# A change to a kernel

A Trainium2 kernel in raw Bass. Each change is traced through the code before it is run; then its result is given, and at the end why.

## The inputs

From the reference program:

~~~python
D_MODEL = 1024
BATCH = 1
SEQ = 256
DEPTH = 2
HEAD_DIM = 64
RET_HEADS = 4
RET_DK = 64
RET_DV = 128
DIL_HEADS = 4
SB_HEADS = 4
MIX_WIDTH = RET_HEADS * RET_DV + DIL_HEADS * HEAD_DIM + SB_HEADS * HEAD_DIM
IN_SIZES = (RET_HEADS * RET_DK, RET_HEADS * RET_DK, RET_HEADS * RET_DV, RET_HEADS * RET_DV,
            DIL_HEADS * HEAD_DIM, DIL_HEADS * HEAD_DIM, DIL_HEADS * HEAD_DIM,
            SB_HEADS * HEAD_DIM, SB_HEADS * HEAD_DIM, SB_HEADS * HEAD_DIM)
IN_WIDTH = sum(IN_SIZES)
D_FF = 2816
BLOCK = 128
RET_CHUNK = 128
WINDOWS = (128, 512, 2048)
DILATIONS = (1, 4, 16)
ROPE_THETA = 10000.0
ALPHA = (2.0 * DEPTH) ** 0.25
BETA = (8.0 * DEPTH) ** -0.25
LN_EPS = 1e-5
GN_EPS = 1e-6
FFN_RES = 0.5
N_MOD = 9
GRID_W = 64
CTX_LEN = 256
N_Q_HEADS = 8
N_KV_HEADS = 2
ATTN_WIDTH = N_Q_HEADS * HEAD_DIM
KV_WIDTH = N_KV_HEADS * HEAD_DIM
Q_BLOCK = 128
POOL_WINDOWS = (2, 4, 8, 16)
N_POOL_GROUPS = 4
POOL_GROUP_DIM = 128
CONV_WIDTH = D_MODEL
CONV_K = 3
def setup_inputs(seed=0):
    out = dict(first_inputs(seed))
    for name, value in second_inputs(seed + 1).items():
        if name != "x":
            out[name + "_2"] = value
    return out
def setup_inputs(seed=0):
    import zlib
    import numpy as np
    out = dict(_drawn_inputs(seed))
    spreads = {}
    factors = {'b_ada': 5.326,
     'ctx_2': 8.0,
     'c_ctx_2': 5.193,
     'b_mod_2': 8.0,
     'q_norm_g_2': 8.0,
     'k_norm_g_2': 8.0,
     'pool_scale_2': 8.0}
    for name, (base, spread) in spreads.items():
        noise = np.random.default_rng([zlib.crc32(name.encode()), seed]).standard_normal(out[name].shape)
        drawn = base * np.exp(spread * noise) if base else spread * noise
        out[name] = __import__('jax').numpy.asarray(drawn.astype(out[name].dtype))
    for name, factor in factors.items():
        out[name] = (out[name] * factor).astype(out[name].dtype)
    return out
~~~

## The kernel

This version passes the check below. Parts that the changes do not touch are left out, as marked.

~~~python
from contextlib import ExitStack
import numpy as np
import concourse.bass as bass
from concourse import mybir
F32 = mybir.dt.float32
R32 = mybir.dt.float32r
ALU = mybir.AluOpType
ACT = mybir.ActivationFunctionType
AX_X = mybir.AxisListType.X
P = 128
S = 256
TT = S // P
D = 1024
KC = D // P
FF = 2816
TILES = FF // P
STEP = 2 * P
PAIRS = (TILES - 2) // 4
LAYERS = 2
HD = 64
# ... lines 21 to 30 left out
RQ, RK, RV, RG, DQ, DK, DV, SQ, SK, SV = 0, 256, 512, 1024, 1536, 1792, 2048, 2304, 2560, 2816
RET, DIL, STB = 0, 1, 2
# ... lines 33 to 36 left out
FIRST_JOBS = 2
JOBS_LAYER = 3 * PAIRS
assert FIRST_JOBS + LAYERS * JOBS_LAYER == JOBS
# ... lines 40 to 47 stand in the diff
class Steps:
    def __init__(self, sem, names):
        self.s, self.names, self.next = sem, list(names), 0
    def at(self, name, inst=0):
        return inst * len(self.names) + self.names.index(name) + 1
    def sig(self, name):
        assert self.names[self.next] == name, (self.names[self.next], name)
        self.next = (self.next + 1) % len(self.names)
        return self.s
def stack_constants():
# ... lines 58 to 89 left out
    row, col = np.repeat(np.arange(S // 64), 64).astype(f32), np.tile(np.arange(64), S // 64).astype(f32)
# ... lines 91 to 103 left out
def build(nc, A, out):
    with ExitStack() as ctx:
# ... lines 106 to 109 left out
        def steps(name, names):
            return Steps(sem(name), names)
# ... lines 112 to 118 left out
        W = sb("W", [P, SLOTS, 2048])
        tmp = sb("tmp", [P, TT, D])
# ... lines 121 to 123 left out
        uT = sb("uT", [P, KC, S])
        y_tok = tmp
        first_mod = [W_mod[:, 0, :], W_mod[:, 1, :]] + [W[:, s, :] for s in (6, 7, 3, 4, 5)] + [W_mod[:, 0, :]]
        gate_row = sb("gate_row", [P, D])
        gain_row = sb("gain_row", [P, D])
        att_0 = sb("att_0", [P, D])
        mod_acc = sb("mod_acc", [P, D])
        mod_bias = sb("mod_bias", [P, 256])
        mod_out = sb("mod_out", [P, 256])
        first_row = [mod_out, mod_acc[:, 0:256]]
# ... lines 134 to 140 stand in the diff
        scale_c = sb("scale_c", [P, KC])
        u_scale = sb("u_scale", [P, KC])
# ... lines 143 to 154 left out
        psum = ctx.enter_context(nc.psum_tensor("psum", [P, 8, 512], F32))
        def part(of, at, *shape):
            n = int(np.prod(shape))
            v = of[:, at:at + n]
            names = "abcd"[:len(shape)]
            if len(shape) > 1:
                v = v.rearrange(f"p ({' '.join(names)}) -> p {' '.join(names)}", **dict(zip(names[:-1], shape)))
            return v
# ... lines 163 to 165 left out
        silu_g = part(att_0, 0, 2, S)
# ... lines 167 to 173 left out
        h_hi = part(parts, 16384, 2, S)
        h_lo = part(parts, 16896, 2, S)
# ... lines 176 to 185 stand in the diff
        prob = carve(3584, 2, 512)
        probT = carve(4608, 2, 512)
        ctx_uT = carve(5632, KC, S)
        squares = carve(5632, TT, 12 * HD)
        pooledT = part(att_0, 0, 4, S)
# ... lines 191 to 231 left out
        pe_mod = sem("mod_acc_summed")
        cond_made = sem("conditions")
        cond_set = sem("cond_now_set")
        mod_taken = sem("mod_taken")
# ... lines 236 to 260 left out
        qm_clean = sem("qm_zeroed_again")
        tr_pe = sem("turned_banks")
# ... lines 263 to 276 stand in the diff
                             for n in range(16)], [])
                      + ["yT0", "yT1", "out"])
        m2_act = steps("mix2_act", P2 + ["grp0", "grp1", "rms", "kT", "q"]
                       + ["e0"] + sum([([f"e{n + 1}"] if n < 15 else []) + [f"PT{n}"] for n in range(16)], []) + ["yT0"])
        m2_dve = steps("mix2_dve", ["pool0", "pool1", "sq", "rope", "q"] + [f"max{n}" for n in range(16)]
                       + ["y", "yT1"])
        cv_pe = steps("conv_pe", [f"f{fb}" for fb in range(KC)] + ["out"])
# ... lines 284 to 296 left out
        before = {}
# ... lines 298 to 308 left out
        def _(sp):
            def mod_bias_row(job, first=False):
                if not first:
                    sp.wait_ge(mod_taken, job)
                sp.dma_start(mod_bias[0:97:32, :], A["mod_b"][ds(job, 1), :].rearrange("a (h n) -> (a h) n", h=4)
                             ).then_inc(bias_landed, 16)
            def mix_bias_row(job, n):
                sp.wait_ge(mod_taken, job - 1 if n else job)
# ... lines 317 to 320 left out
            def mod_chunk(job, c, row=None):
                sp.wait_ge(mod_freed[c % 2], 2 * job + c // 2)
                if c == 3:
                    if row is None:
                        mod_bias_row(job)
                    else:
                        mix_bias_row(job, row)
                sp.dma_start(part(W_mod[:, c % 2, :], 0, 2, D), chunk_of(job, c)).then_inc(mod_landed[c % 2], 16)
            for job in range(FIRST_JOBS):
                for c in range(4):
                    b = 4 * job + c
                    if b == 7:
                        mod_bias_row(1)
                        sp.wait_ge(mod_freed[0], 1)
                    sp.dma_start(part(first_mod[b], 0, 2, D), chunk_of(job, c)).then_inc(first_landed[b], 16)
                    if b == 0:
                        sp.wait_ge(zeroed, 1)
                        mod_bias_row(0, True)
            sp.dma_start(x_tok[:, :, :], A["x"].rearrange("(t p) d -> p t d", p=P)).then_inc(s_x, 16)
            def step_weights(l, k, parity, j, used, between=lambda: None):
                names = ("ffn1_w_gate", "ffn1_w_up", "ffn1_w_down") if k == 0 else ("ffn2_w_gate", "ffn2_w_up", "ffn2_w_down")
                b = 3 * ((parity + k) % 2)
                sp.wait_ge(lo_gu, used)
                for n in range(2):
                    src = A[names[n]][ds(l, 1), :, ds(j * STEP, STEP)]
# ... lines 346 to 348 left out
                sp.wait_ge(lo_d, used)
                src = A[names[2]][ds(l, 1), ds(j * STEP, STEP), :]
                sp.dma_start(part(W[:, b + 2, :], 0, 2, D), src.rearrange("a (k p) n -> p (a k) n", p=P)
                             ).then_inc(landed[b + 2], 16)
            def ffn_stream(l, k):
                base = 1 + l * (2 * TILES) + k * TILES
                step_weights(l, k, 0, 0, max(base - 2, 1))
# ... lines 356 to 361 stand in the diff
                        def chunk(c):
                            mod_chunk(l * JOBS_LAYER + i + (FIRST_JOBS + 2 * PAIRS * k), c)
                        step_weights(l, k, r + 1, i * 2 + (r + 1), base + i * 4 + 2 * r, lambda: chunk(2 * r))
                        chunk(2 * r + 1)
            for l in range(LAYERS):
                ffn_stream(l, 0)
                def mix_chunks(first, end):
                    for n in range(first, end):
                        mod_chunk(l * JOBS_LAYER + (FIRST_JOBS + PAIRS + n // 4), n % 4, n // 4)
                for u in range(MIX_USES):
                    s = MIX_S[u]
                    if u in MIX_CHUNKS:
                        mix_chunks(*MIX_CHUNKS[u])
                    if u < 2:
                        sp.wait_ge(pn_x, l * 6 + 2)
                    elif u < 6:
# ... lines 378 to 386 stand in the diff
                        r0 = 256 * (u - MIX_IN_USES)
                        src = A["w_out"][ds(l, 1), r0:r0 + 256, :]
                        dst = part(W[:, s, :], 0, 2, D)
                    sp.dma_start(dst, src.rearrange("a (k p) n -> p (a k) n", p=P)).then_inc(landed[s], 16)
                ffn_stream(l, 1)
            sp.wait_ge(m_pe.s, m_pe.at("out", LAYERS - 1))
            for g in (2, 0, 1, 3, 4):
                s = MIXIN_S[g]
                if g == 1:
                    sp.wait_ge(lo_gu, 1 + FFN_TILES)
                    sp.wait_ge(lo_d, 1 + FFN_TILES)
# ... lines 398 to 403 left out
            for g in range(4):
                if g == 3:
                    sp.wait_ge(pe_down, 1 + FFN_TILES)
# ... lines 407 to 418 left out
            def expert_stream(layer, first_wait):
                for s in first_wait:
                    sem_, n = first_wait[s]
                    sp.wait_ge(sem_, n)
                    expert_slot(layer, 0, s)
                with sp.Fori(1, EXPERTS) as e:
                    for s in range(SLOTS):
                        sp.wait_ge(e_pe.s, e_pe.at(slot_use(s), e + (EXPERTS * layer - 1)))
# ... lines 427 to 431 left out
            for u in range(12):
                sp.wait_ge(e_pe.s, e_pe.at(slot_use(u), EXPERTS - 1))
# ... lines 434 to 436 left out
            for s in range(4):
                sp.wait_ge(cv_pe.s, cv_pe.at(f"f{2 * (s // 3) + 1}"))
# ... lines 439 to 442 left out
            for t in range(TT):
                sp.wait_ge(pn_x, 2 + 2 * 9 + t + 1)
                sp.dma_start(out[P * t:P * t + P, :], x_tok[:, t, :]).then_inc(s_out, 16)
            sp.wait_ge(s_out, 16 * TT)
        @block.gpsimd
        def _(pool):
            pool.memset(mod_bias[:, :], 0.0).then_inc(zeroed, 1)
            pool.dma_start(cvec[:, 0, :, :], A["cvec"]).then_inc(s_cvec, 16)
            def columns(s, row, need=None):
# ... lines 452 to 456 left out
                for n, dst in enumerate((shift_c, scale_c)):
                    pool.dma_start(dst[:, :], mod_rows[ds(row + n, 1), :].rearrange("a (k p) -> p (a k)", p=P)
                                   ).then_inc(cols_landed, 16)
                if s:
                    for n, dst in (("ln_g", gain_c), ("ln_b", bias_c)):
                        pool.dma_start(dst[:, :], A[n][s - 1:s, :].rearrange("a (k p) -> p (a k)", p=P)).then_inc(cols_landed, 16)
            def gate(s, row, need=None):
                if need is not None:
# ... lines 465 to 470 stand in the diff
                    pool.wait_ge(x_biased, s - 1)
                pool.dma_start(gain_row[:, :], A["ln_g"][ds(s - 1, 1), :].to_broadcast([P, D])).then_inc(gain_landed, 16)
            def bias(s):
                pool.wait_ge(x_gained, s)
                pool.dma_start(gain_row[:, :], A["ln_b"][ds(s - 1, 1), :].to_broadcast([P, D])).then_inc(lnb_landed, 16)
            def set_cond(job, first=False):
                if not first:
# ... lines 478 to 482 left out
            for name in CONSTS:
                pool.dma_start(K[name][:], A[name]).then_inc(s_const, 16)
# ... lines 485 to 496 left out
            pool.dma_start(ctx_tok, A["ctx"].rearrange("(t p) d -> p t d", p=P)).then_inc(s_ctx, 16)
# ... lines 498 to 503 left out
            for n in CONSTS2:
                dst = {"pool": pool_c, "w_grp": w_grp, "rope2": rope2, "qk_gain": qk_gain, "p_scale": p_scale,
                       "w_router": w_router, "conv_w": conv_w, "slot_no": slot_no}[n]
                pool.dma_start(dst, A[n]).then_inc(s_const2, 16)
            pool.wait_ge(tr_pe, 4 * 9)
            pool.memset(qm[:, 4:8, :], 0.0).then_inc(qm_clean, 1)
            for s in range(6, 10):
                row = MOD2 + 3 * (s - 6)
# ... lines 512 to 518 left out
            pool.dma_start(bias_late, A["ln_b"][9:10, :].to_broadcast([P, D])).then_inc(lnb_late, 16)
        @block.tensor
        def _(pe):
            ident = K["ident"]
            def mod_quarter(job, done, c, bank=6, first=None):
                if c == 0:
                    if first is None:
                        pe.wait_ge(mod_taken, job)
                    pe.wait_ge(cond_set, done + 1)
                if first is None:
                    pe.wait_ge(mod_landed[c % 2], job * 32 + 16 * (c // 2 + 1 - 2 * FIRST_JOBS))
# ... lines 530 to 538 left out
            def mod_sum(job, bank=6, acc=mod_acc):
                pe.wait_ge(mod_freed[1], job * 2 + 2)
                pe.wait_ge(mod_taken, job)
                for q in range(4):
                    ins = pe.matmul(psum[32 * q:32 * q + 32, bank, 0:256], K["ones"][:, 0:32], acc[:, 256 * q:256 * q + 256],
                                    start=True, stop=True, skip_group_check=True)
                ins.then_inc(pe_mod, 1)
# ... lines 546 to 564 left out
            def turned(inst):
                if inst in UT_TURNS:
                    pe.wait_ge(tr_first, 1 + UT_TURNS.index(inst))
                pe.wait_ge(tr_act, inst + 2)
                pe.wait_ge(tr_dve, inst + 2)
            def ffn(l, k):
# ... lines 571 to 599 left out
                with pe.Fori(0, PAIRS) as i:
                    for t in range(1, 5):
                        gate_up(t + 1, i)
                        if t == 3:
                            mod_sum(l * JOBS_LAYER + i + (FIRST_JOBS + 2 * PAIRS * k))
# ... lines 605 to 611 stand in the diff
                        if tt == 0 and kc % 2 == 0:
                            at.append(slots(kc // 2))
                        w = part(W[:, at[kc // 2], :], 0, 2, D)
                        for h in range(2):
                            ins = pe.matmul(psum[:, 2 * tt + h, :], src[:, kc, P * tt:P * tt + P],
                                            w[:, kc % 2, 512 * h:512 * h + 512], start=(kc == 0), stop=(kc == KC - 1),
# ... lines 618 to 623 stand in the diff
                    s = MIX_S[u]
# ... lines 625 to 660 stand in the diff
                    kind, hb = ATT[b]
                    for hh in range(2):
                        q, k_ = qm[:, NH * kind + 2 * hb + hh, :], kT[:, 2 * kind + hb, :]
                        bk = psum[:, 4 + 2 * (b % 2) + hh, :]
                        if kind == DIL:
                            pe.matmul(bk[:, 0:P], q[:, 0:P], k_[:, 0:P], start=True, stop=True)
                            ins = pe.matmul(bk[:, P:3 * P], q[:, P:S], k_[:, :], start=True, stop=True)
                        else:
                            pe.matmul(bk[:, 0:S], k_[:, 0:P], q[:, :], start=True, stop=True)
                            ins = pe.matmul(bk[:, S:3 * P], k_[:, P:S], q[:, P:S], start=True, stop=True)
                    ins.then_inc(m_pe.sig(f"A{b}"), 1)
                def second(b):
                    kind, hb = ATT[b]
                    bk = psum[:, 4 + 2 * (b % 2):6 + 2 * (b % 2), :]
                    if kind == DIL:
                        pe.wait_ge(m_dve.s, m_dve.at(f"p{b}", l))
                        for hh in range(2):
                            for c in range(3):
                                ins = pe.transpose(bk[:, hh, P * c:P * c + P], att[b % 2][:, hh, P * c:P * c + P], ident[:, :])
                    else:
                        pe.wait_ge(m_dve.s, m_dve.at(f"lk{b}", l))
                        for hh in range(2):
                            lk = stb_z[:, hh, :]
                            pe.matmul(bk[:, hh, 0:3 * P], K["later"][:, :], lk, start=True, stop=False, skip_group_check=True)
                            ins = pe.matmul(bk[:, hh, P:S], K["ones"][:, :], lk[:, S:3 * P], start=False, stop=True,
                                            skip_group_check=True)
                    ins.then_inc(m_pe.sig(f"B{b}"), 1)
                def values(b):
                    kind, hb = ATT[b]
                    if kind == DIL:
                        pe.wait_ge(m_act.s, m_act.at(f"PT{b}", l))
                    elif kind == STB:
                        pe.wait_ge(m_dve.s, m_dve.at(f"am{b}", l))
                    else:
                        pe.wait_ge(m_dve.s, m_dve.at(f"r{b}", l))
                    for hh in range(2):
                        h, w = 2 * hb + hh, VW[kind]
                        pT = dil_pT[:, hh, :] if kind == DIL else att[b % 2][:, hh, :]
                        v = proj[:, :, VCOL[kind] + w * h:VCOL[kind] + w * h + w]
                        if kind == RET:
                            o = [psum[:, t, w * h:w * h + w] for t in range(TT)]
                        else:
                            o = [psum[:, 1 + kind, S * t + w * h:S * t + w * h + w] for t in range(TT)]
                        pe.matmul(o[0], pT[:, 0:P], v[:, 0, :], start=True, stop=True)
# ... lines 705 to 732 stand in the diff
            pe.wait_ge(s_const, 16 * len(CONSTS))
            for job in range(FIRST_JOBS):
                pe.wait_ge(mod_taken, job + 1)
# ... lines 736 to 799 left out
            def qk2(n):
# ... lines 801 to 931 left out
        def _(act):
            copy = ACT.Identity
            def mod_row(job, row=mod_out):
                act.wait_ge(mod_taken, job + 1)
                act.dma_start(mod_rows[ds(job, 1), :].rearrange("a (h n) -> (a h) n", h=4), row[0:97:32, :]
                              ).then_inc(mod_stored, 16)
# ... lines 938 to 943 left out
            def turn_tiles(inst, s, split=False):
                act.wait_ge(tr_pe, inst * 4 + 3)
                for kc in range(KC // 2):
                    src = psum[:, 6, P * kc:P * kc + P]
# ... lines 948 to 952 left out
            def turn_first(inst, s):
                act.wait_ge(cols_ready, s + 1)
                for kc in range(KC):
                    if kc % 4 == 0:
                        act.wait_ge(tr_pe, inst * 4 + kc // 4 + 1)
                    src = psum[:, 4 + kc // 4, P * (kc % 4):P * (kc % 4) + P]
# ... lines 959 to 983 left out
            def ffn(l, k, then=None):
# ... lines 985 to 992 left out
                def silu(t, i=0):
# ... lines 994 to 996 left out
                    act.activation(silu_g[:, t % 2, :], psum[:, 4 + t % 2, 0:S], ACT.Silu).then_inc(act_silu, 1)
                high_down(0)
                silu(0)
                with act.Fori(0, PAIRS) as i:
                    for t in range(1, 5):
# ... lines 1002 to 1004 left out
                        if t == 4:
                            mod_row(l * JOBS_LAYER + i + (FIRST_JOBS + 2 * PAIRS * k))
# ... lines 1007 to 1009 left out
                silu(TILES - 1)
# ... lines 1011 to 1034 stand in the diff
                        for t in range(TT):
                            blk = att[b % 2][:, hh, 0:P] if t == 0 else att[b % 2][:, hh, P:3 * P]
                            ins = act.activation(blk, blk, ACT.Exp, bias=neg_max[:, b // 2, 2 * hh + t:2 * hh + t + 1])
                    ins.then_inc(m_act.sig(f"exp{b}"), 1)
                def logs(b):
                    act.wait_ge(m_dve.s, m_dve.at(f"na{b}", l))
                    act.activation(stb_l, stb_l, ACT.Exp)
                    act.drain()
                    act.activation(stb_l, stb_l, ACT.Ln, bias=K["ones"][:, 0:1]).then_inc(m_act.sig(f"ln{b}"), 1)
                def p_turned(b):
                    act.wait_ge(m_pe.s, m_pe.at(f"B{b}", l))
                    act.activation(dil_pT, psum[:, 4 + 2 * (b % 2):6 + 2 * (b % 2), 0:3 * P], copy
                                   ).then_inc(m_act.sig(f"PT{b}"), 1)
# ... lines 1048 to 1063 stand in the diff
            for job in range(FIRST_JOBS):
                mod_row(job, first_row[job])
            act.wait_ge(s_const, 16 * len(CONSTS))
            act.wait_ge(zeroed, 3)
            for l in range(LAYERS):
# ... lines 1069 to 1073 left out
                else:
                    norm_turn(3, 4, split=True)
                ffn(l, 0)
                norm_turn(3 * l + 1, 4 * l + 1)
                mixer(l)
# ... lines 1079 to 1084 stand in the diff
            act.drain()
            for b in range(4):
# ... lines 1087 to 1097 left out
            for t in range(TT):
                act.wait_ge(m2_pe.s, m2_pe.at(f"c{t}"))
                act.activation(ctx_kv[:, t, :], psum[:, t, 0:256], copy).then_inc(m2_act.sig(f"c{t}"), 1)
# ... lines 1101 to 1114 left out
            act.activation(kT2[:, :], psum[:, 4, :], copy).then_inc(m2_act.sig("kT"), 1)
# ... lines 1116 to 1122 left out
            def exp2(n):
# ... lines 1124 to 1127 left out
            for n in range(16):
# ... lines 1129 to 1131 left out
                act.activation(probT[:, n % 2, :], psum[:, 6 + n % 2, :], copy).then_inc(m2_act.sig(f"PT{n}"), 1)
            act.wait_ge(m2_pe.s, m2_pe.at("yT0"))
            act.activation(uT[:, 0:2, :], part(psum[:, 4, :], 0, 2, S), copy).then_inc(m2_act.sig("yT0"), 1)
# ... lines 1135 to 1165 left out
            for fb in range(KC):
# ... lines 1167 to 1169 left out
                bk = psum[:, 4 + 2 * (fb % 2), :]
# ... lines 1171 to 1177 left out
        def _(dve):
            mul, add, sub = ALU.mult, ALU.add, ALU.subtract
            def mod_blocks(job, done, b0, b1, acc=mod_acc):
                for b in range(b0, b1):
                    c, kk = b // 2, b % 2
                    if b:
                        dve.drain()
                    if kk == 0 or b == b0:
                        dve.wait_ge(mod_landed[c % 2], job * 32 + 16 * (c // 2 + 1 - 2 * FIRST_JOBS))
                    w = part(W_mod[:, c % 2, :], 0, 2, D)[:, kk, :]
                    col = cond[:, ds(job, 1), b:b + 1].rearrange("p a k -> p (a k)")
                    if b == 0:
                        dve.wait_ge(pe_mod, done + 1)
                        ins = dve.tensor_scalar(acc[:, :], w, col, None, mul)
                    else:
                        ins = dve.scalar_tensor_tensor(acc[:, :], w, col, acc[:, :], mul, add)
                    if kk:
                        ins.then_inc(mod_freed[c % 2], 1)
            def mod_row(job, ready, bank=6, row=None, bias=mod_bias, odd=0):
                dve.wait_ge(*ready)
                if bias is mod_bias:
                    dve.wait_ge(bias_landed, job * 16 + (16 - 16 * odd))
                else:
                    dve.wait_ge(odd_bias, 16 * odd)
                if row is None:
                    dve.wait_ge(mod_stored, job * 16)
                    row = mod_out
                dve.tensor_tensor(row[:, :], psum[:, bank, 0:256], bias[:, :], add).then_inc(mod_taken, 1)
# ... lines 1206 to 1224 left out
            def turn_tiles(inst, split=False):
                dve.wait_ge(tr_pe, inst * 4 + 4)
                for kc in range(KC // 2, KC):
                    src = psum[:, 7, P * (kc % 4):P * (kc % 4) + P]
# ... lines 1229 to 1342 left out
            def rotate(l, kind, table):
                for t in range(TT):
# ... lines 1345 to 1347 left out
                    x4, a4, b4 = (part(v, 0, 2 * NH, 2, 32) for v in (x, rope_a, rope_b))
# ... lines 1349 to 1352 left out
                        dve.tensor_tensor(b4[:, :, n, :], x4[:, :, 1 - n, :], s8, mul)
                    dve.drain()
# ... lines 1355 to 1391 stand in the diff
                    return x.unsqueeze(1).to_broadcast([P, 2, n])
                def maxima(b):
                    dve.wait_ge(m_pe.s, m_pe.at(f"A{b}", l))
# ... lines 1395 to 1400 left out
                    dve.tensor_reduce(m[:, :, 1], a[:, :, P:3 * P], AX_X, ALU.max, negate=True).then_inc(m_dve.sig(f"max{b}"), 1)
                def weighted(b):
                    dve.wait_ge(m_act.s, m_act.at(f"exp{b}", l))
                    for hh in range(2):
                        a, d = att[b % 2][:, hh, :], den[:, 4 * (b // 2) + 2 * hh:4 * (b // 2) + 2 * hh + 2]
                        dve.scalar_tensor_tensor(a[:, 0:P], a[:, 0:P], 1.0, K["windows"][:, P:S], mul, mul, accum_out=d[:, 0:1])
                        ins = dve.scalar_tensor_tensor(a[:, P:3 * P], a[:, P:3 * P], 1.0, K["windows"][:, :], mul, mul,
                                                       accum_out=d[:, 1:2])
                    ins.then_inc(m_dve.sig(f"p{b}"), 1)
                def dil_out(b):
                    dve.wait_ge(m_pe.s, m_pe.at(f"C{b}", l))
# ... lines 1412 to 1419 left out
                    ins.then_inc(m_dve.sig(f"y{b}"), 1)
                def neg_abs(b):
                    dve.wait_ge(m_pe.s, m_pe.at(f"A{b}", l))
                    dve.tensor_scalar(stb_z, pair(b), HD ** -0.5, None, mul)
                    dve.drain()
                    dve.scalar_tensor_tensor(stb_l, stb_z, -1.0, stb_z, mul, ALU.min).then_inc(m_dve.sig(f"na{b}"), 1)
# ... lines 1426 to 1428 left out
                def keeps(b):
                    dve.wait_ge(m_act.s, m_act.at(f"ln{b}", l))
# ... lines 1431 to 1434 left out
                    mask_own(stb_z).then_inc(m_dve.sig(f"lk{b}"), 1)
                def sticks(b):
                    dve.wait_ge(m_pe.s, m_pe.at(f"B{b}", l))
                    dve.tensor_tensor(att[b % 2], att[b % 2], pair(b), add).then_inc(m_dve.sig(f"s{b}"), 1)
                def stick_mask(b):
                    dve.wait_ge(m_act.s, m_act.at(f"a{b}", l))
                    mask_own(att[b % 2]).then_inc(m_dve.sig(f"am{b}"), 1)
                def stick_out(b):
                    dve.wait_ge(m_pe.s, m_pe.at(f"C{b}", l))
                    c = P * (b // 2)
                    dve.tensor_copy(y_tok[:, :, 768 + c:768 + c + P], part(psum[:, 3, :], 0, TT, S)[:, :, c:c + P]
                                    ).then_inc(m_dve.sig(f"y{b}"), 1)
                def decayed(b):
                    dve.wait_ge(m_pe.s, m_pe.at(f"A{b}", l))
                    h = 2 * ATT[b][1]
# ... lines 1450 to 1468 stand in the diff
                decayed(5)
                stick_out(3)
                dve.wait_ge(m_pe.s, m_pe.at("C5", l))
# ... lines 1472 to 1478 left out
                dve.tensor_scalar(rstd[:, :], mv[:, :, 1], GN_EPS, None, add).then_inc(m_dve.sig("gn_var"), 1)
                dve.wait_ge(m_act.s, m_act.at("gn_sqrt", l))
# ... lines 1481 to 1486 left out
                                          mv[:, n, 0:1], rstd[:, n:n + 1], sub, mul)
                dve.drain()
# ... lines 1489 to 1494 stand in the diff
            dve.tensor_tensor(cvec[:, 0, :, :], cvec[:, 0, :, :], cvec[:, 1, :, :], mul)
            dve.drain()
# ... lines 1497 to 1500 left out
            for job in range(FIRST_JOBS):
# ... lines 1502 to 1505 left out
            dve.wait_ge(mod_stored, 16 * FIRST_JOBS)
            for l in range(LAYERS):
# ... lines 1508 to 1517 left out
                mixer(l)
# ... lines 1519 to 1524 stand in the diff
                ffn(l, 1, (1, 0) if l == 0 else None)
                if l == LAYERS - 1:
                    dve.engine_nop().then_inc(tr_dve, 1)
# ... lines 1528 to 1547 left out
            heads = [(part(proj2[:, t, 0:512], 0, 8, HD), t, 0, 8, 0) for t in range(TT)]
# ... lines 1549 to 1593 left out
            def experts(layer):
                X = slice(0, EXPERTS)
# ... lines 1596 to 1608 left out
                src, dst = route[X, 0, :], route[X, 1, :]
                for r in range(CAP // 8):
# ... lines 1611 to 1614 left out
                    src, dst = dst, route[X, 1 + (r + 1) % 2, :]
# ... lines 1616 to 1619 left out
                dve.tensor_tensor(route[X, 3, :], route[X, 3, :], route[X, 1, :], mul).then_inc(r_dve.sig("slot"), 1)
# ... lines 1621 to 1721 left out
~~~

## The check

Each version is built for the chip and then run in the instruction-level simulator with its race detector on. The run must end, and the outputs must be finite and agree with the reference within bounds. A version can fail by a data race, a semaphore race, a deadlock, NaN or inf, wrong values, a read of memory that it has not written, or a refusal by the build. The simulator fills memory that was never written with NaN and refuses most reads of bytes that still belong to an earlier tile. The race detector takes semaphore waits and drains, with what follows from them, as order. Queue order serves between TensorE's matmuls and transposes, except in the row-tile case below; on another engine it does not order a compute instruction's write after an earlier compute instruction's read, whatever the distance. It also counts as data races, when nothing orders them, two engines on one PSUM bank and 32-partition quadrant, reads included; two matmuls from different row tiles of one tiling mode into one bank and quadrant; and two Pool instructions in which different Q7 cores both read or both write the same 16 partitions, the cores being counted from each operand's start partition. A wait on an engine's compute instruction covers its earlier compute instructions. Most reads of SBUF or PSUM bytes last written under another tensor's name are refused, padding included.

## Change 1, to the kernel above

~~~diff
--- before.py
+++ after.py
@@ -40,8 +40,8 @@
 MIX_IN_USES = IN_W * D // (P * 2048)
 MIX_USES = MIX_IN_USES + D * D // (P * 2048)
 MIX_S = tuple(6 + u % 6 for u in range(MIX_IN_USES)) + (0, 1, 2, 6)
-MIX_SUMS = (2, 4, 6, 8, 11)
-MIX_CHUNKS = {2: (0, 2), 6: (2, 10), 8: (10, 14), 10: (14, 18), 12: (18, 20)}
+MIX_GROUPS = (3, 4, 5, 0, 1, 2)
+MIX_CHUNKS = {2: (0, 2), 6: (2, 8), 8: (8, 12), 10: (12, 16), 12: (16, 18)}
 SLOTS = 12
 UT_TURNS = [0, 1, 3, 4, 5, 7, 9, 10, 11, 12]
 ATT = [(DIL, 0), (STB, 0), (DIL, 1), (STB, 1), (RET, 0), (RET, 1)]
@@ -134,7 +134,7 @@
         cond = sb("cond", [P, JOBS, KC])
         cond_now = sb("cond_now", [P, KC, 32])
         mix_bias = [mod_bias, cond_now[:, :, :].rearrange("p k n -> p (k n)")]
-        mix_acc = [mod_acc, att_0]
+        mix_acc = [mod_acc, att_0, mod_acc, mod_acc, mod_acc]
         cvec = sb("cvec_sb", [P, 2, 3, KC])
         ctx_mod = cvec[:, 0, 0:2, :]
         shift_c = sb("shift_c", [P, KC])
@@ -176,10 +176,10 @@
         proj = carve(0, TT, IN_W)
         kT = carve(6144, 6, S)
         att = [part(att_0, 0, 2, 3 * P), y_tok[:, :, 0:3 * P]]
-        dil_pT = proj[:, :, 0:3 * P]
+        dil_pT = proj[:, :, RG:RG + 3 * P]
         stb_z = proj[:, :, DQ:DQ + 3 * P]
         stb_l = proj[:, :, SQ:SQ + 3 * P]
-        rope_a, rope_b = tmp[:, 0, 0:512], tmp[:, 1, 0:512]
+        rope_a, rope_b = gate_row[:, 0:512], gate_row[:, 512:1024]
         proj2 = carve(0, TT, MIX2_W)
         ctx_kv = carve(2560, TT, 256)
         kT2 = carve(3072, 512)
@@ -263,14 +263,12 @@
         tr_act = sem("uT_half_act")
         tr_dve = sem("uT_half_dve")
         s_out = sem("out_stored")
-        m_pe = steps("mixer_pe", [f"proj{n}" for n in range(12)] + [f"qk{g}" for g in range(6)] + ["A0", "A1"]
-                     + sum([([f"B{b}"] if b < 4 else []) + [f"C{b}"] + ([f"A{b + 2}"] if b < 4 else [])
-                            for b in range(6)], []) + ["out"])
-        m_act = steps("mixer_act", [f"ev{n}" for n in range(12)] + ["silu_g", "qk0", "qk2", "qk4", "exp0", "ln1",
-                                    "PT0", "exp2", "a1", "PT2", "ln3", "a3", "gn_sqrt"])
-        m_dve = steps("mixer_dve", ["rot0", "rot1", "qk1", "qk3", "qk5", "max0", "na1", "p0", "lk1", "max2", "y0",
-                                    "s1", "am1", "p2", "na3", "y1", "lk3", "y2", "s3", "r4", "am3", "r5", "y3",
-                                    "gn_var", "y"])
+        m_pe = steps("mixer_pe", "p30 p31 p40 p41 p50 qk2 p51 qk3 p00 qk4 qk5 A0 p01 A1 B0 p10 C0 A2 B1 p11 C1 A3 B2 p20 C2 "
+                     "qk0 qk1 B3 A4 C3 A5 C4 C5 p21 out".split())
+        m_act = steps("mixer_act", "ev30 ev31 ev40 ev41 ev50 qk2 ev51 ev00 qk4 exp0 ev01 ln1 PT0 ev10 exp2 a1 ev11 PT2 ln3 "
+                      "ev20 qk0 a3 gn_sqrt ev21 silu_g".split())
+        m_dve = steps("mixer_dve", "rot1 qk3 qk5 max0 p0 na1 rot0 lk1 max2 s1 y0 am1 p2 y1 na3 lk3 y2 qk1 s3 r4 am3 r5 y3 "
+                      "gn_var y".split())
         P2 = [f"c{t}" for t in range(TT)] + [f"p{t}{g}" for t in range(TT) for g in range(3)]
         m2_pe = steps("mix2_pe", P2 + ["pool0", "pool1", "grp0", "grp1", "kT", "q"] + ["S0", "S1", "T0", "S2"]
                       + sum([([f"T{n + 1}"] if n < 15 else []) + [f"V{n}"] + ([f"S{n + 3}"] if n < 13 else [])
@@ -356,6 +354,8 @@
                 if l == 0 and k == 0:
                     sp.wait_ge(mod_freed[1], 4)
                 if k == 1:
+                    for c in (2, 3):
+                        mod_chunk(l * JOBS_LAYER + (FIRST_JOBS + 2 * PAIRS - 1), c, PAIRS - 1)
                     sp.wait_ge(m_pe.s, m_pe.at("out", l))
                 with sp.Fori(0, PAIRS) as i:
                     for r in range(2):
@@ -378,9 +378,9 @@
                         sp.wait_ge(pe_down, l * (2 * TILES) + (1 + TILES))
                     elif s >= 6:
                         last = u - 6 if u < MIX_IN_USES else s
-                        sp.wait_ge(m_pe.s, m_pe.at(f"proj{2 * (last // 2) + 1}", l))
+                        sp.wait_ge(m_pe.s, m_pe.at(f"p{MIX_GROUPS[last // 2]}1", l))
                     if u < MIX_IN_USES:
-                        g, half = u // 2, u % 2
+                        g, half = MIX_GROUPS[u // 2], u % 2
                         src = A["w_in"][ds(l, 1), 512 * half:512 * half + 512, 512 * g:512 * g + 512]
                         dst = part(W[:, s, :], 0, 4, 512)
                     else:
@@ -465,6 +465,8 @@
                     pool.wait_ge(mod_stored, need)
                 pool.wait_ge(pn_x, s * 2 + 2)
                 pool.wait_ge(zeroed, 3)
+                if s in (1, 4):
+                    pool.wait_ge(m_dve.s, m_dve.at("rot0", s // 3))
                 pool.dma_start(gate_row[:, :], mod_rows[ds(row, 1), :].to_broadcast([P, D])).then_inc(rows_landed, 16)
             def gain(s):
                 if s > 1:
@@ -605,7 +607,7 @@
                         down(t, i)
                 down(TILES - 1)
                 pe.wait_ge(mod_taken, l * JOBS_LAYER + (FIRST_JOBS + PAIRS + 2 * PAIRS * k))
-            def times_rows(src, slots):
+            def times_rows(src, slots, between=lambda: None):
                 at = []
                 for tt in range(TT):
                     for kc in range(KC):
@@ -618,6 +620,7 @@
                                             skip_group_check=True)
                     if tt == 0:
                         ins.then_inc(acc_t0, 1)
+                        between()
                 return ins
             def mixer(l):
                 def slot(u):
@@ -625,36 +628,20 @@
                     n = STEPS // 2 + 2 if s < 3 else MIX_S[:u + 1].count(s)
                     pe.wait_ge(landed[s], (l * LAYER_FILLS[s] + n) * 16)
                     return s
-                for g in range(6):
-                    for t in range(TT):
-                        n = 2 * g + t
-                        if n >= 4:
-                            pe.wait_ge(m_act.s, m_act.at(f"ev{n - 4}", l))
-                        for kc in range(KC):
-                            u = 2 * g + kc // 4
-                            s = slot(u) if kc % 4 == 0 else MIX_S[u]
-                            ins = pe.matmul(psum[:, 4 + n % 4, :], uT[:, kc, P * t:P * t + P],
-                                            part(W[:, s, :], 0, 4, 512)[:, kc % 4, :], start=(kc == 0), stop=(kc == KC - 1))
-                        ins.then_inc(m_pe.sig(f"proj{n}"), 1)
-                        if n in MIX_SUMS:
-                            row = MIX_SUMS.index(n)
-                            mod_sum(l * JOBS_LAYER + (FIRST_JOBS + PAIRS + row), 0, mix_acc[row % 2])
-                for g in range(6):
+                def project(g, t, bank):
+                    for kc in range(KC):
+                        u = 2 * MIX_GROUPS.index(g) + kc // 4
+                        s = slot(u) if kc % 4 == 0 else MIX_S[u]
+                        ins = pe.matmul(psum[:, bank, :], uT[:, kc, P * t:P * t + P],
+                                        part(W[:, s, :], 0, 4, 512)[:, kc % 4, :], start=(kc == 0), stop=(kc == KC - 1))
+                    ins.then_inc(m_pe.sig(f"p{g}{t}"), 1)
+                def row_sum(n):
+                    mod_sum(l * JOBS_LAYER + (FIRST_JOBS + PAIRS + n), 3 if n < 4 else 6, mix_acc[n])
+                def heads_turned(g, bank):
                     kind, hb = g // 2, g % 2
-                    if g < 4:
-                        pe.wait_ge(m_act.s, m_act.at(f"ev{8 + g}", l))
-                    if g == 0:
-                        pe.wait_ge(m_dve.s, m_dve.at("rot0", l))
-                    if g == 2:
-                        pe.wait_ge(m_dve.s, m_dve.at("rot1", l))
-                    if g == 4:
-                        pe.wait_ge(m_act.s, m_act.at("qk0", l))
-                        pe.wait_ge(m_act.s, m_act.at("ev11", l))
-                    if g == 5:
-                        pe.wait_ge(m_dve.s, m_dve.at("qk1", l))
                     for n, col in enumerate((QCOL[kind], KCOL[kind])):
                         for t in range(TT):
-                            ins = pe.transpose(psum[:, 4 + g % 4, S * n + P * t:S * n + P * t + P],
+                            ins = pe.transpose(psum[:, bank, S * n + P * t:S * n + P * t + P],
                                                proj[:, t, col + P * hb:col + P * hb + P], ident[:, :])
                     ins.then_inc(m_pe.sig(f"qk{g}"), 1)
                 def scores(b):
@@ -705,28 +692,66 @@
                         pe.matmul(o[1], pT[:, P:S], v[:, 0, :], start=True, stop=False)
                         ins = pe.matmul(o[1], pT[:, S:3 * P], v[:, 1, :], start=False, stop=True)
                     ins.then_inc(m_pe.sig(f"C{b}"), 1)
-                for g in (2, 4):
-                    pe.wait_ge(m_act.s, m_act.at(f"qk{g}", l))
+                project(3, 0, 4)
+                project(3, 1, 5)
+                project(4, 0, 6)
+                row_sum(0)
+                project(4, 1, 7)
+                pe.wait_ge(m_act.s, m_act.at("ev30", l))
+                project(5, 0, 4)
+                row_sum(1)
+                pe.wait_ge(m_act.s, m_act.at("ev40", l))
+                pe.wait_ge(m_dve.s, m_dve.at("rot1", l))
+                heads_turned(2, 6)
+                pe.wait_ge(m_act.s, m_act.at("ev31", l))
+                project(5, 1, 5)
+                row_sum(2)
+                pe.wait_ge(m_act.s, m_act.at("ev41", l))
+                heads_turned(3, 7)
+                project(0, 0, 0)
+                pe.wait_ge(m_act.s, m_act.at("ev51", l))
+                heads_turned(4, 6)
+                pe.wait_ge(m_dve.s, m_dve.at("qk3", l))
+                heads_turned(5, 7)
+                scores(0)
+                project(0, 1, 1)
+                pe.wait_ge(m_act.s, m_act.at("qk4", l))
                 pe.wait_ge(m_dve.s, m_dve.at("qk5", l))
-                scores(0)
                 scores(1)
-                for b in range(6):
-                    if b < 4:
-                        second(b)
-                    if b == 4:
-                        pe.wait_ge(mod_taken, l * JOBS_LAYER + (FIRST_JOBS + 2 * PAIRS))
-                    if b == 2:
-                        pe.wait_ge(m_dve.s, m_dve.at("y0", l))
-                    if b == 3:
-                        pe.wait_ge(m_dve.s, m_dve.at("y1", l))
-                    values(b)
-                    if b < 4:
-                        if ATT[b][0] == STB:
-                            pe.wait_ge(m_dve.s, m_dve.at(f"s{b}", l))
-                        scores(b + 2)
+                second(0)
+                row_sum(3)
+                pe.wait_ge(m_act.s, m_act.at("ev00", l))
+                project(1, 0, 0)
+                values(0)
+                scores(2)
+                second(1)
+                pe.wait_ge(m_act.s, m_act.at("ev01", l))
+                project(1, 1, 1)
+                pe.wait_ge(mod_taken, l * JOBS_LAYER + (FIRST_JOBS + 2 * PAIRS - 1))
+                values(1)
+                scores(3)
+                second(2)
+                pe.wait_ge(m_act.s, m_act.at("ev10", l))
+                project(2, 0, 0)
+                pe.wait_ge(m_dve.s, m_dve.at("y0", l))
+                values(2)
+                pe.wait_ge(m_dve.s, m_dve.at("rot0", l))
+                heads_turned(0, 4)
+                heads_turned(1, 5)
+                second(3)
+                pe.wait_ge(m_act.s, m_act.at("qk0", l))
+                pe.wait_ge(m_dve.s, m_dve.at("qk1", l))
+                scores(4)
+                pe.wait_ge(m_dve.s, m_dve.at("y1", l))
+                values(3)
+                scores(5)
+                pe.wait_ge(m_act.s, m_act.at("ev20", l))
+                values(4)
+                values(5)
+                project(2, 1, 4)
                 turn(y_tok, lambda t: (m_dve.s, m_dve.at("y", l)))
                 turned(l * 4 + 2)
-                times_rows(uT, lambda u: slot(MIX_IN_USES + u)).then_inc(m_pe.sig("out"), 1)
+                times_rows(uT, lambda u: slot(MIX_IN_USES + u), lambda: row_sum(4)).then_inc(m_pe.sig("out"), 1)
             for job in range(FIRST_JOBS):
                 for c in range(4):
                     mod_quarter(job, job, c, bank=job, first=job)
@@ -1011,24 +1036,19 @@
                 if then is not None:
                     high_gate_up(*then, 1)
             def mixer(l):
-                for n in range(12):
-                    act.wait_ge(m_pe.s, m_pe.at(f"proj{n}", l))
-                    act.activation(proj[:, n % 2, 512 * (n // 2):512 * (n // 2) + 512], psum[:, 4 + n % 4, :], copy
-                                   ).then_inc(m_act.sig(f"ev{n}"), 1)
-                    if n in (5, 7, 9):
-                        mod_row(l * JOBS_LAYER + (FIRST_JOBS + PAIRS + (n - 5) // 2))
-                act.drain()
-                act.activation(proj[:, :, RG:RG + 512], proj[:, :, RG:RG + 512], ACT.Silu).then_inc(m_act.sig("silu_g"), 1)
-                mod_row(l * JOBS_LAYER + (FIRST_JOBS + PAIRS + 3))
-                for g in (0, 2, 4):
+                def evacuate(g, t, bank):
+                    act.wait_ge(m_pe.s, m_pe.at(f"p{g}{t}", l))
+                    act.activation(proj[:, t, 512 * g:512 * g + 512], psum[:, bank, :], copy).then_inc(m_act.sig(f"ev{g}{t}"), 1)
+                def row_out(n):
+                    mod_row(l * JOBS_LAYER + (FIRST_JOBS + PAIRS + n))
+                def heads(g, bank):
                     kind, hb = g // 2, g % 2
-                    bk = psum[:, 4 + g % 4, :]
+                    bk = psum[:, bank, :]
                     act.wait_ge(m_pe.s, m_pe.at(f"qk{g}", l))
                     for hh in range(2):
                         rows_ = slice(64 * hh, 64 * hh + 64)
                         act.activation(qm[rows_, NH * kind + 2 * hb + hh, :], bk[rows_, 0:S], copy)
                     act.activation(kT[:, 2 * kind + hb, :], bk[:, S:2 * S], copy).then_inc(m_act.sig(f"qk{g}"), 1)
-                mod_row(l * JOBS_LAYER + (FIRST_JOBS + PAIRS + 4))
                 def exps(b):
                     act.wait_ge(m_dve.s, m_dve.at(f"max{b}", l))
                     for hh in range(2):
@@ -1048,16 +1068,38 @@
                 def stick(b):
                     act.wait_ge(m_dve.s, m_dve.at(f"s{b}", l))
                     act.activation(att[b % 2], att[b % 2], ACT.Exp).then_inc(m_act.sig(f"a{b}"), 1)
+                evacuate(3, 0, 4)
+                evacuate(3, 1, 5)
+                evacuate(4, 0, 6)
+                evacuate(4, 1, 7)
+                evacuate(5, 0, 4)
+                heads(2, 6)
+                row_out(0)
+                evacuate(5, 1, 5)
+                row_out(1)
+                evacuate(0, 0, 0)
+                heads(4, 6)
+                row_out(2)
                 exps(0)
+                evacuate(0, 1, 1)
                 logs(1)
                 p_turned(0)
+                evacuate(1, 0, 0)
                 exps(2)
                 stick(1)
+                evacuate(1, 1, 1)
                 p_turned(2)
                 logs(3)
+                act.wait_ge(m_pe.s, m_pe.at("C2", l))
+                evacuate(2, 0, 0)
+                heads(0, 4)
                 stick(3)
+                row_out(3)
                 act.wait_ge(m_dve.s, m_dve.at("gn_var", l))
                 act.activation(rstd[:, :], rstd[:, :], ACT.Sqrt).then_inc(m_act.sig("gn_sqrt"), 1)
+                evacuate(2, 1, 4)
+                act.drain()
+                act.activation(proj[:, :, RG:RG + 512], proj[:, :, RG:RG + 512], ACT.Silu).then_inc(m_act.sig("silu_g"), 1)
                 turn(l * 4 + 2)
             act.wait_ge(s_cvec, 16)
             act.activation(cvec[:, 1, :, :], cvec[:, 0, :, :], ACT.Sigmoid).then_inc(cond_sig, 1)
@@ -1079,6 +1121,7 @@
                 for t in range(2):
                     high_gate_up(l, 1, t)
                 norm_turn(3 * l + 2, 4 * l + 3, split=True)
+                mod_row(l * JOBS_LAYER + (FIRST_JOBS + 2 * PAIRS - 1))
                 ffn(l, 1, (1, 0) if l == 0 else None)
             act.wait_ge(ctx_cols, 32)
             act.activation(ctx_mod[:, 1, :], ctx_mod[:, 1, :], copy, bias=K["ones"][:, 0:1])
@@ -1355,37 +1398,25 @@
                     dve.tensor_tensor(x4[:, :, 0, :], a4[:, :, 0, :], b4[:, :, 0, :], sub)
                     ins = dve.tensor_tensor(x4[:, :, 1, :], a4[:, :, 1, :], b4[:, :, 1, :], add)
                 ins.then_inc(m_dve.sig(f"rot{table}"), 1)
+            def mixer_row(l, n):
+                job = l * JOBS_LAYER + (FIRST_JOBS + PAIRS + n)
+                mod_row(job, (pe_mod, job - FIRST_JOBS + 2), 3 if n < 4 else 6, None, mix_bias[n % 2], 2 * l + (n + 1) // 2)
             def mixer(l):
-                def mixer_blocks(n):
+                def mixer_blocks(n, first=0, end=KC):
                     job = l * JOBS_LAYER + (FIRST_JOBS + PAIRS + n)
-                    mod_blocks(job, job - FIRST_JOBS - (1 if n else 0), 0, KC, mix_acc[n % 2])
-                def mixer_row(n):
-                    job = l * JOBS_LAYER + (FIRST_JOBS + PAIRS + n)
-                    mod_row(job, (pe_mod, job - FIRST_JOBS + 2), 0, None, mix_bias[n % 2], 2 * l + (n + 1) // 2)
+                    mod_blocks(job, job - FIRST_JOBS - (1 if n == 1 else 0), first, end, mix_acc[n])
                 def rotated(table, kind, group):
                     dve.drain()
-                    dve.wait_ge(m_act.s, m_act.at(f"ev{2 * group + 1}", l))
+                    dve.wait_ge(m_act.s, m_act.at(f"ev{group}1", l))
                     rotate(l, kind, table)
-                mixer_blocks(0)
-                mixer_blocks(1)
-                rotated(0, RET, 0)
-                mixer_row(0)
-                mixer_blocks(2)
-                mixer_row(1)
-                mixer_blocks(3)
-                mixer_row(2)
-                rotated(1, DIL, 3)
-                mixer_blocks(4)
-                mixer_row(3)
-                for g in (1, 3, 5):
+                def heads(g, bank):
                     kind, hb = g // 2, g % 2
-                    bk = psum[:, 4 + g % 4, :]
+                    bk = psum[:, bank, :]
                     dve.wait_ge(m_pe.s, m_pe.at(f"qk{g}", l))
                     for hh in range(2):
                         rows_ = slice(64 * hh, 64 * hh + 64)
                         dve.tensor_copy(qm[rows_, NH * kind + 2 * hb + hh, :], bk[rows_, 0:S])
                     dve.tensor_copy(kT[:, 2 * kind + hb, :], bk[:, S:2 * S]).then_inc(m_dve.sig(f"qk{g}"), 1)
-                mixer_row(4)
                 def pair(b):
                     return psum[:, 4 + 2 * (b % 2):6 + 2 * (b % 2), 0:3 * P]
                 def both(x, n):
@@ -1450,19 +1481,33 @@
                     dve.tensor_tensor(att[b % 2][:, :, 0:S], pair(b)[:, :, 0:S], K["decay"][:, h:h + 2, :], mul)
                     dve.tensor_tensor(att[b % 2][:, :, S:3 * P], pair(b)[:, :, S:3 * P], K["decay"][:, h:h + 2, 0:P], mul
                                       ).then_inc(m_dve.sig(f"r{b}"), 1)
+                mixer_blocks(0)
+                rotated(1, DIL, 3)
+                mixer_blocks(1)
+                mixer_row(l, 0)
+                mixer_blocks(2)
+                mixer_row(l, 1)
+                heads(3, 7)
+                mixer_blocks(3, 0, 6)
+                mixer_row(l, 2)
+                heads(5, 7)
                 maxima(0)
+                mixer_blocks(3, 6, 8)
+                weighted(0)
                 neg_abs(1)
-                weighted(0)
+                rotated(0, RET, 0)
                 keeps(1)
+                mixer_row(l, 3)
                 maxima(2)
+                sticks(1)
                 dil_out(0)
-                sticks(1)
                 stick_mask(1)
                 weighted(2)
+                stick_out(1)
                 neg_abs(3)
-                stick_out(1)
                 keeps(3)
                 dil_out(2)
+                heads(1, 5)
                 sticks(3)
                 decayed(4)
                 stick_mask(3)
@@ -1489,6 +1534,7 @@
                 dve.wait_ge(m_act.s, m_act.at("silu_g", l))
                 dve.tensor_tensor(y_tok[:, :, 0:512], y_tok[:, :, 0:512], proj[:, :, RG:RG + 512], mul).then_inc(m_dve.sig("y"), 1)
                 turn(l * 4 + 2)
+                mixer_blocks(4)
             for sem_ in (hi_gu, hi_d, lo_gu, lo_d, pe_gu, pe_down, act_silu, dve_h, tr_act, tr_dve, pe_mod):
                 dve.engine_nop().then_inc(sem_, 1)
             dve.wait_ge(cond_sig, 1)
@@ -1519,6 +1565,7 @@
                 for t in range(2):
                     low_gate_up(l, 1, t)
                 plus_bias(s + 1)
+                mixer_row(l, 4)
                 columns(s + 2, (tr_act, 4 * l + 3))
                 norm(s + 1, ((acc_t0, s + 2), (m_pe.s, m_pe.at("out", l))), ALPHA, 1.0, LN_EPS)
                 turn_tiles(4 * l + 3, split=True)
~~~

### Trace

1. Hunks in order.
- `MIX_GROUPS`, `MIX_CHUNKS`: projection groups run 3,4,5,0,1,2. The SP loop issues 18 chunks.
- `mix_acc`: only row 1 uses att_0.
- `dil_pT` goes to RG columns 1024..1407. `rope_a/b` go to gate_row.
- Step name lists are rewritten.
- SP: row 4's chunks 2 and 3 move into `ffn_stream(l, 1)`, and the reload waits are renamed.
- Pool: `gate(1)` and `gate(4)` wait for rot0.
- PE: `between`, and projections interleaved with attention. Banks 4-7, 0 and 1 hold projections. Row sums use bank 3, then bank 6.
- ACT and DVE: matching reorder. Row 4's blocks, take and store come late.

2. Does each `sig` sequence match its list?
- PE issues p30 p31 p40 p41 p50 qk2 p51 qk3 p00 qk4 qk5 A0 p01 A1 B0 p10 C0 A2 B1 p11 C1 A3 B2 p20 C2 qk0 qk1 B3 A4 C3 A5 C4 C5 p21 out, equal to the list.
- ACT: ev30..ev50, qk2, ev51, ev00, qk4, exp0, ev01, ln1, PT0, ev10, exp2, a1, ev11, PT2, ln3, ev20, qk0, a3, gn_sqrt, ev21, silu_g. Equal.
- DVE: rot1 qk3 qk5 max0 p0 na1 rot0 lk1 max2 s1 y0 am1 p2 y1 na3 lk3 y2 qk1 s3 r4 am3 r5 y3 gn_var y. Equal.

3. Weight slots. MIX_IN_USES = 3072*1024/(128*2048) = 12. Uses 0..5 hold groups 3,4,5 in slots 6..11; uses 6..11 hold 0,1,2. Use 6 waits p31, use 8 p41, use 10 p51. Use 15 has s=6, so last//2 = 3, group 0, `p01`, which is the last reader of slot 6. `project(2, 1, 4)` reads slots 10 and 11 late. Their next fill is in the following layer, and `ffn_stream(l, 1)` and "out" stand between.

4. Chunks, l=0, PAIRS=5, JOBS_LAYER=15, mixer jobs 7..11. Row 0 waits `mod_freed` 14 and 15. Row 1 chunk 2 needs `mod_freed[0]` ≥ 17, which `mixer_blocks(1)` gives after rot1; rot1 needs only ev31, from uses 0 and 1. Row 2 chunk 2 needs 19. Row 3 chunk 2 needs 21, from `mixer_blocks(3, 0, 6)`, before which DVE needs only qk3. Row 4 chunks 0 and 1 need 22 on each semaphore; `mixer_blocks(3, 6, 8)` completes them after max0. Max0 needs p00 first on PE, and uses 6 and 7 are already issued. No cycle.

5. Row 4 chunk 2 needs 23. DVE consumes chunk 0 after its turn. SP has by then issued the output weights and the first ffn step, so neither the turn nor times_rows lacks data. `row_sum(4)` sits after t0 and waits `mod_freed[1]` ≥ 24, then t1 and "out" follow. SP waits for "out" only after these chunks. The loop closes without a deadlock.

6. Row accumulators. pe_mod holds 1 + jobs summed from job 2. Row 0 starts at ≥6, row 1 at ≥6, row 2 at ≥8, row 3 at ≥9, row 4 at ≥10. Each but row 1's, which uses att_0, covers the previous reader of mod_acc. Row 2's wait needs `row_sum(1)`, whose `mod_taken` ≥ 8 comes from `mixer_row(l, 0)` before `mixer_blocks(2)`. Row 3's needs `row_sum(2)` with mod_taken 9, from `mixer_row(l, 1)`. The split of row 3 resumes at b=6 with a drain and a landing wait.

7. mod_out and bias. `mixer_row(1)` waits mod_stored 128, so ACT must reach `row_out(0)` after heads(2,6). PE reaches qk2 after `row_sum(1)`, rot1 and ev40, all earlier. `mixer_row(3)` waits 160, from `row_out(2)`, placed before exps(0). `mixer_row(l, 4)` waits 176, from `row_out(3)` after stick(3). Bias for n=4 overwrites mod_bias after `mod_taken` 10, which is row 2 taken.

8. Bank 3. Row 3's sum waits mod_taken 10 and is read by `mixer_row(l, 3)`. `values(1)` writes bank 3 only behind mod_taken ≥ 2+10-1 = 11. Bank 6 for row 4: `turned` has passed, and the next transposes there depend on DVE's norm, which follows `mixer_row(l, 4)`.

9. Banks 4-7. ev30, ev40, ev31, ev41 are each waited before reuse. `heads_turned(4, 6)` overwrites ACT's head 2 source; ev51 follows qk2 on ACT, so the wait covers it. `heads_turned(5, 7)` waits qk3. `scores(1)` waits qk4 and qk5. `scores(2)` has PT0 through `values(0)`; `scores(3)` has am1, later than s1. `scores(4)` waits qk0 and qk1; `scores(5)` follows am3. `project(2, 1, 4)` follows `values(4)`, whose r4 wait ends the read of bank 4. The final turn waits y, which waits silu_g, after ev21.

10. Banks 0 and 1. project(1,0) waits ev00, project(1,1) ev01, project(2,0) ev10. `values(4)` waits ev20, later on ACT than ev11, so both banks are free. The PSUM collision rule by bank and quadrant, as the Trainium skill's "PSUM — Partial Sum Buffer" states it, is kept.

11. proj overlays. dil_pT in RG: ACT writes PT0 and PT2 before ev20, and ev20 has `act.wait_ge(m_pe.s, m_pe.at("C2", l))`. PE's C2 waited for PT2, so writes and reads are ordered. stb_z at 1536..1919 is written after A1, beyond qk2 and qk3; stb_l at 2304..2687 also, beyond qk4 and qk5. DV at 2048 is untouched. RQ and RK survive until heads 0 and 1.

12. att and tmp. att[1] is live in tmp when `sticks` and the rotation interleave, so rope in tmp would have clashed; gate_row avoids that. att_0 is written by maxima(0) after row 1's sum, through pe_mod ≥ 8. maxima(2) waits A2, past B0. keeps(3) waits ln3 behind A3, past C1. decayed(5) waits A5, past C3.

13. gate_row. Does the rotation overwrite a live gate, or race the reload? `rotated` begins with a drain, after norm 3l. gate(3l+1) waits pn_x and then rot0 of layer s//3 = 0 or 1; rot0 is on the last rotation instruction. The Pool call order is left out. Were a gain or column load needed by DVE before rot0 queued behind this gate, a hang would follow. No printed line shows that.

14. Other engine order. ACT's ln3 needs na3, which needs A3 and C1; C2 needs PT2 and y0, both earlier. DVE's dil_out(2) needs C2, heads(1,5) qk1's transpose on PE, and s3 needs B3 behind lk3. gn_sqrt precedes ev21 while gn_var needs C5, before p21. None closes a cycle. The late `mod_row` on ACT after norm_turn stores row 11. For layer 0 the second ffn's shift and scale appear to be rows 6 and 7, stored earlier; the needs passed to `columns` are left out.

15. Weighing: no printed line yields a fault. The riskiest new access is the rope scratch in gate_row, closed by the drain in `rotated` and by `pool.wait_ge(m_dve.s, m_dve.at("rot0", s // 3))`. The residual doubt is a hang through Pool's unseen order or through a mod_stored need. The forecast is a pass.

Verdict before the run: it passes the check (chance of passing: 80 in 100).

### Result

The version passed the check.

## Why change 1 passed

A near version failed with a data race:

~~~text
PsumBankConflict: PSUM bank conflict (core 0): DVE READ(psum) and the earlier PE WRITE(psum) both use PSUM bank 3, partitions 0-31, and nothing orders them: the earlier instruction is PE instruction #1705 and engine DVE is only synchronized with PE instructions through #1704.
Prior Instruction I-1943 :  PE Matmult wait:S[mod_taken]>=11 out=[dt.float32@psum_set+1536:[[4096, 32], [1, 256]]] in=[dt.float32@mod_acc_set:[[1024, 128], [1, 256]], dt.float32@k_ones_set:[[128, 128], [1, 32]]] start_tensor_calc=True stop_tensor_calc=True tile_size=(128, 32) tile_position=(0, 0) 
[cut]
~~~

From that version to this one:

~~~diff
--- before.py
+++ after.py
@@ -608,5 +608,5 @@
                 down(TILES - 1)
                 pe.wait_ge(mod_taken, l * JOBS_LAYER + (FIRST_JOBS + PAIRS + 2 * PAIRS * k))
-            def times_rows(src, slots):
+            def times_rows(src, slots, between=lambda: None):
                 at = []
                 for tt in range(TT):
@@ -621,4 +621,5 @@
                     if tt == 0:
                         ins.then_inc(acc_t0, 1)
+                        between()
                 return ins
             def mixer(l):
@@ -636,5 +637,5 @@
                     ins.then_inc(m_pe.sig(f"p{g}{t}"), 1)
                 def row_sum(n):
-                    mod_sum(l * JOBS_LAYER + (FIRST_JOBS + PAIRS + n), 3, mix_acc[n])
+                    mod_sum(l * JOBS_LAYER + (FIRST_JOBS + PAIRS + n), 3 if n < 4 else 6, mix_acc[n])
                 def heads_turned(g, bank):
                     kind, hb = g // 2, g % 2
@@ -751,6 +752,5 @@
                 turn(y_tok, lambda t: (m_dve.s, m_dve.at("y", l)))
                 turned(l * 4 + 2)
-                times_rows(uT, lambda u: slot(MIX_IN_USES + u)).then_inc(m_pe.sig("out"), 1)
-                row_sum(4)
+                times_rows(uT, lambda u: slot(MIX_IN_USES + u), lambda: row_sum(4)).then_inc(m_pe.sig("out"), 1)
             for job in range(FIRST_JOBS):
                 for c in range(4):
@@ -1401,5 +1401,5 @@
             def mixer_row(l, n):
                 job = l * JOBS_LAYER + (FIRST_JOBS + PAIRS + n)
-                mod_row(job, (pe_mod, job - FIRST_JOBS + 2), 3, None, mix_bias[n % 2], 2 * l + (n + 1) // 2)
+                mod_row(job, (pe_mod, job - FIRST_JOBS + 2), 3 if n < 4 else 6, None, mix_bias[n % 2], 2 * l + (n + 1) // 2)
             def mixer(l):
                 def mixer_blocks(n, first=0, end=KC):
@@ -1566,7 +1566,7 @@
                     low_gate_up(l, 1, t)
                 plus_bias(s + 1)
+                mixer_row(l, 4)
                 columns(s + 2, (tr_act, 4 * l + 3))
                 norm(s + 1, ((acc_t0, s + 2), (m_pe.s, m_pe.at("out", l))), ALPHA, 1.0, LN_EPS)
-                mixer_row(l, 4)
                 turn_tiles(4 * l + 3, split=True)
                 ffn(l, 1, (1, 0) if l == 0 else None)
~~~

The easiest place to break is row 4's sum, because `times_rows` fills banks 0 to 3 and DVE's `norm` takes them after `acc_t0` and `out`.

The near version issued `row_sum(4)` behind the `out` increment, into bank 3. Its first quarter is the printed Matmult: `mod_taken` >= 11, from `mod_acc`, at `psum_set+1536`, which is bank 3 (3 × 512). DVE was synchronized only through #1704, likely the `out` matmul, and #1705 came next. The unnamed DVE read is likely in `norm`, whose code is left out. The sum would also overwrite 256 columns of t=1's result.

Here `3 if n < 4 else 6` moves the sum to a bank `times_rows` does not use. `between()` puts it before the `out` matmul, so a wait on `out` covers it. `turned(l * 4 + 2)` stands between the earlier readers of bank 6 and the sum. DVE reads it in `mixer_row(l, 4)`, which waits for `pe_mod` 11 and now precedes `norm`, and so the transposes that follow.

The deciding rule is that two engines on one bank and 32-partition quadrant need an order. The check and the message state it, and the Trainium skill's "PSUM — Partial Sum Buffer" agrees.

On a chip. No chip run of this version is shown, and a pass in the simulator leaves that open.

The trace in hindsight. The forecast was right. Step 8 decided it: row 4 in bank 6, read by `mixer_row(l, 4)` ahead of `norm`. It did not say that `times_rows` owns bank 3 at that time.

Step 12 is false at "live in tmp when `sticks` and the rotation interleave": DVE runs `rotated(0, RET, 0)` before `keeps(1)` and `sticks(1)`, so the printed order shows no such interleaving.

Steps 13 and 14 left Pool's call order and the `columns` needs open, as those lines are left out. The pass settles that neither hangs in the simulator. Step 8's claim about the next transposes also rests partly on left-out lines.

To carry over. When a row sum or other side matmul is moved next to an accumulation, check that its bank is outside the banks the accumulation's reader takes.
